# A change to a kernel

A Trainium2 kernel in Tile. Each change is traced through the code before it is run; then its result is given, and at the end why.

## The inputs

From the reference program:

~~~python
D_MODEL = 1024
BATCH = 1
SEQ = 256
DEPTH = 2
N_HEADS = 16
HEAD_DIM = D_MODEL // N_HEADS
D_FF = 4 * D_MODEL
N_MIXERS = 2
N_A_LAYERS = (DEPTH + 1) // 2
N_B_LAYERS = DEPTH // 2
NUM_BUCKETS = 32
MAX_DISTANCE = 128
MOBA_BLOCK = 256
MOBA_TOPK = 3
MOBA_Q_CHUNK = 64
DSA_Q_LORA = 256
DSA_KV_LORA = 256
IDX_HEADS = 8
IDX_DIM = 64
DSA_TOPK_MAX = 256
DSA_Q_CHUNK = 128
DSA_IN_DIM = DSA_Q_LORA + DSA_KV_LORA + IDX_DIM + IDX_HEADS
EPS = 1e-6
NEG = -1e30
N_CONV_LAYERS = DEPTH // 2
N_ATTN_LAYERS = DEPTH - N_CONV_LAYERS
CONV_WIDTH = 3
HEAD_DIM_2 = 64
N_HEADS_2 = D_MODEL // HEAD_DIM_2
BRANCHES = ((128, 1), (512, 4), (2048, 16))
N_BRANCHES = len(BRANCHES)
Q_WIDTH = N_BRANCHES * N_HEADS_2 * HEAD_DIM_2
D_FF_2 = -(-8 * D_MODEL // (3 * 256)) * 256
ROPE_THETA = 10000.0
RMS_EPS = 1e-6
NEG_INF = -1e30
_drawn_inputs = setup_inputs
def setup_inputs(seed=0):
    out = dict(first_inputs(seed))
    for name, value in second_inputs(seed + 1).items():
        if name != "x":
            out[name + "_2"] = value
    return out
def setup_inputs(seed=0):
    import zlib
    import numpy as np
    out = dict(_drawn_inputs(seed))
    spreads = {}
    factors = {}
    for name, (base, spread) in spreads.items():
        noise = np.random.default_rng([zlib.crc32(name.encode()), seed]).standard_normal(out[name].shape)
        drawn = base * np.exp(spread * noise) if base else spread * noise
        out[name] = __import__('jax').numpy.asarray(drawn.astype(out[name].dtype))
    for name, factor in factors.items():
        out[name] = (out[name] * factor).astype(out[name].dtype)
    return out
~~~

## The kernel

This version passes the check below. Parts that the changes do not touch are left out, as marked.

~~~python
import math
from contextlib import ExitStack
import numpy as np
import concourse.bass as bass
from concourse import mybir
from concourse._compat import with_exitstack
from concourse.masks import make_identity
F32 = mybir.dt.float32
F32R = mybir.dt.float32r
BF16 = mybir.dt.bfloat16
I32 = mybir.dt.int32
AF = mybir.ActivationFunctionType
ALU = mybir.AluOpType
AX = mybir.AxisListType
PSUM = bass.MemoryType.PSUM
P = 128
S = 256
D = 1024
KT = D // P
H = 16
NH = 16
CT = 8
CUTS = 4
LINE = 128
TILE_US = 0.327
EPS = 1e-6
NEG = -1e30
FF2 = 2816
GAINS = [
# ... lines 30 to 35 left out
def gain_columns():
    at, n = {}, 0
    for name, i in GAINS:
        at[(name, i)] = n
        n += 2 if name.startswith("dsa_g") else KT
    return at, n
GCOL, NG = gain_columns()
GROWS = [("final_norm", None), ("mix_norm_post_2", 0), ("ffn_norm_post_2", 0), ("mix_norm_post_2", 1), ("ffn_norm_post_2", 1)]
C_MASK = 0
C_FREQ = 768
C_SIGN = 769
C_CAUSAL = 770
NC_KEPT = 770
NC_COLS = 1026
def shape_constants():
    c = np.zeros((P, NC_COLS), np.float32)
    pos = np.arange(S)
    nat = 4 * (pos % 64) + pos // 64
# ... lines 54 to 70 left out
def bucket_onehot():
    dist = 255 - np.arange(383)
    n = np.maximum(dist, 0)
    nf = np.maximum(n, 1).astype(np.float32)
    large = 16 + (np.log(nf / np.float32(16)) / np.float32(math.log(8.0)) * np.float32(16)).astype(np.int32)
    bucket = np.where(n < 16, n, np.minimum(large, 31))
    bucket = np.where(dist < 0, 32, bucket)
    return (np.arange(33)[:, None] == bucket[None, :]).astype(np.float32)
class Stream:
    def __init__(self, tc, pool, dram, plan):
        self.nc, self.pool, self.dram, self.plan = tc.nc, pool, dram, plan
        self.n = 0
        self.chunks = {}
    def ensure(self, c):
# ... lines 85 to 87 left out
        t = self.pool.tile([P, CT * P], F32, tag="wT", name=f"wT{c}", bufs=4)
        h = self.pool.tile([P, CT * P], F32R, tag="wH", name=f"wH{c}", bufs=5)
        lo = self.pool.tile([P, CT * P], F32R, tag="wL", name=f"wL{c}", bufs=5)
        cuts = 2 if c < 2 else 1
        w = CT * P // cuts
        for i in range(cuts):
            at = slice(i * w, (i + 1) * w)
            nc.sync.dma_start(t[:, at], self.dram[c, :, at])
        w = CT * P // max(cuts, CUTS)
        for i in range(max(cuts, CUTS)):
# ... lines 98 to 101 left out
    def take(self, name, r, c, n=1):
        j = self.n % CT
        assert j + n <= CT
        self.ensure(self.n // CT)
        h, lo = self.chunks[self.n // CT]
        for i in range(n):
            self.plan.append((name, r, c + i))
        self.n += n
        at = slice(j * P, (j + n) * P)
        return h[:, at], lo[:, at]
class Result:
    def __init__(self, K):
        self.__dict__["K"] = K
    def __getattr__(self, name):
        self.K.wait(lambda: name in self.__dict__)
        return self.__dict__[name]
class Kernel:
    def __init__(self, ctx, tc, plan, aps, stop=None):
        self.tc, self.nc, self.plan, self.aps, self.stop = tc, tc.nc, plan, aps, stop
        self.cp = ctx.enter_context(tc.tile_pool(name="cp", bufs=1))
        self.wp = ctx.enter_context(tc.tile_pool(name="wp", bufs=1))
        self.sp = ctx.enter_context(tc.tile_pool(name="sp", bufs=1))
        self.psA = ctx.enter_context(tc.tile_pool(name="psA", bufs=2, space=PSUM))
        self.psB = ctx.enter_context(tc.tile_pool(name="psB", bufs=4, space=PSUM))
        self.dp = ctx.enter_context(tc.tile_pool(name="dp", bufs=1, space=bass.MemoryType.DRAM))
        self.W = Stream(tc, self.wp, aps["w"], plan)
        self.sp.tile([P, LINE // 8], F32, name="half")
        self.uid = 0
        self.t, self.tasks = 0.0, []
    def later(self, us, f):
        self.tasks.append((self.t + us, len(self.tasks), f))
    def spent(self, tiles):
        self.t += tiles * TILE_US
        while self.tasks and min(self.tasks)[0] <= self.t:
            self.run_task()
    def run_task(self):
        task = min(self.tasks)
        self.tasks.remove(task)
        with self.tc.issue_after(self.last.ins):
            task[2]()
    def wait(self, ready):
        while not ready():
            self.run_task()
    def name(self, s):
        self.uid += 1
        return f"{s}_{self.uid}"
    def bankA(self):
        return self.psA.tile([P, 1024], F32, tag="A", name=self.name("A"))
    def bankB(self):
        return self.psB.tile([P, 512], F32, tag="B", name=self.name("B"))
    def lt(self, shape, tag, bufs=1, dt=F32):
        return self.lp.tile(shape, dt, tag=tag, name=self.name(tag), bufs=bufs)
    def st(self, shape, tag, bufs=1, dt=F32):
        return self.sp.tile(shape, dt, tag=tag, name=self.name(tag), bufs=bufs)
    def small(self, n, bufs=12):
        return self.st([P, n], f"sm{n}", bufs)
    def mm3(self, out, w, x, start, stop):
        mm = self.nc.tensor.matmul
        (wh, wl), (xh, xl) = w, x
        mm(out, lhsT=wh, rhs=xh, start=start, stop=False, skip_group_check=True)
        mm(out, lhsT=wh, rhs=xl, start=False, stop=False, skip_group_check=True)
        self.last = mm(out, lhsT=wl, rhs=xh, start=False, stop=stop, skip_group_check=True)
    def mm3t(self, out, x, w, start, stop):
        mm = self.nc.tensor.matmul
        (wh, wl), (xh, xl) = w, x
        mm(out, lhsT=xh, rhs=wh, start=start, stop=False, skip_group_check=True)
        mm(out, lhsT=xl, rhs=wh, start=False, stop=False, skip_group_check=True)
        self.last = mm(out, lhsT=xh, rhs=wl, start=False, stop=stop, skip_group_check=True)
    def mm(self, out, lhsT, rhs, start, stop):
        self.nc.tensor.matmul(out, lhsT=lhsT, rhs=rhs, start=start, stop=stop, skip_group_check=True)
    def split_into(self, h, lo, src, scale=None):
        nc = self.nc
        if scale is None:
            nc.scalar.activation(h, src, AF.Copy)
            nc.vector.tensor_tensor(out=lo, in0=src, in1=h, op=ALU.subtract)
        else:
            nc.scalar.activation(h, src, AF.Copy, scale=scale)
            nc.vector.scalar_tensor_tensor(out=lo, in0=src, scalar=scale, in1=h, op0=ALU.mult, op1=ALU.subtract)
    def split(self, src, tag, bufs=1):
        h, lo = self.lt(list(src.shape), tag + "h", bufs, F32R), self.lt(list(src.shape), tag + "l", bufs, F32R)
        self.split_into(h[:], lo[:], src)
        return h, lo
    def gain(self, name, i, k):
        c = GCOL[(name, i)] + k
        return self.g[:, c:c + 1]
    def gcols(self, name, i):
        c = GCOL[(name, i)]
        return self.g[:, c:c + KT]
    def new_X(self):
        return [self.st([P, KT, S + 64], "X" + t, 1, F32R) for t in "hl"]
    def fill_X(self, X, x, gains, ks):
        for k in ks:
            self.split_into(X[0][:, k, 0:S], X[1][:, k, 0:S], x[:, k, :], gains[:, k:k + 1])
    def cols(self, t, n=2):
        return t.unsqueeze(1).to_broadcast([P, n, S])
    def add_squares(self, acc, src, first, scale=None):
        nc = self.nc
        s = acc if first else self.lt([P, 2, S], "sq", 2)
        if scale is None:
            nc.scalar.activation(s, src, AF.Square)
        else:
            for j in range(2):
                nc.scalar.activation(s[:, j, :], src[:, j, :], AF.Square, scale=scale[:, j:j + 1])
        if not first:
            nc.vector.tensor_tensor(out=acc, in0=acc, in1=s, op=ALU.add)
    def sum_squares(self, x, scale=None, permute=False):
        acc = self.lt([P, 2, S], "sqa")
        for b in range(4):
            at = slice(2 * b, 2 * b + 2)
            self.add_squares(acc, x[:, at, :], b == 0, None if scale is None else scale[:, at])
        o = self.lt([P, S], "ss", 2)
        out, a, b = o[:], acc[:, 0, :], acc[:, 1, :]
        if permute:
            out, a, b = self.by_residue(out), self.residues(a), self.residues(b)
        self.nc.vector.tensor_tensor(out=out, in0=a, in1=b, op=ALU.add)
        return o
    def flat(self, t):
        return t.rearrange("p r i -> p (r i)")
    def residues(self, t):
        return t.rearrange("p (i r) -> p r i", r=4)
    def by_residue(self, t):
        return t.rearrange("p (r i) -> p r i", r=4)
    def token_sums(self, ps, parts, offsets, start=True, stop=True):
        n = len(parts) * len(offsets)
        i = 0
        for ss in parts:
            for j, o in enumerate(offsets):
                self.mm(ps[:, j:j + 1], ss[:, o:o + P], self.ones[:, 0:1], start and i == 0, stop and i == n - 1)
                i += 1
    def variance(self, ps, n, width):
        v = self.small(n)
        self.nc.vector.tensor_scalar(v, ps, 1.0 / width, EPS, op0=ALU.mult, op1=ALU.add)
        return v
    def rsqrt(self, v, n):
        s, r = self.small(n), self.small(n)
        self.nc.scalar.activation(s, v, AF.Sqrt)
        self.nc.vector.reciprocal(r, s)
        return r
    def rows_psum(self, r, n, ps):
        for j in range(n):
            self.nc.tensor.transpose(ps[:, j * P:(j + 1) * P], r[:, j:j + 1].to_broadcast([P, P]), self.ident[:])
        return ps[:, 0:n * P]
    def rows(self, r, n, ps):
        o = self.st([P, n * P], f"Rb{n}", 2)
        self.nc.vector.tensor_copy(o, self.rows_psum(r, n, ps))
        return o
    def rms(self, x, us=(3.0, 2.0)):
        out = Result(self)
        ss = self.sum_squares(x)
        def sums():
            ps = self.bankB()
            self.token_sums(ps, [ss], (0, P))
            out.v = self.variance(ps[:, 0:2], 2, D)
            out.rt = self.rsqrt(out.v, 2)
            self.later(us[1], rows)
        def rows():
            out.rb = self.rows(out.rt, 2, self.bankB())
        self.later(us[0], sums)
        return out
    def group_steps(self, ps, tiles, krange):
        krange = list(krange)
        for k in krange:
            for j, (name, c, X) in enumerate(tiles):
                w = self.W.take(name, k, c)
                self.mm3(ps[:, j * S:(j + 1) * S], w, (X[0][:, k, 0:S], X[1][:, k, 0:S]),
                         start=k == krange[0] and j % 2 == 0,
                         stop=k == krange[-1] and (j % 2 == 1 or j == len(tiles) - 1))
            self.spent(len(tiles))
            yield
    def group(self, name, cols, X, krange):
        ps = self.bankA()
        for _ in self.group_steps(ps, [(name, c, X) for c in cols], krange):
            pass
        return ps.rearrange("p (a b) -> p a b", a=4)
    def accum_steps(self, name, accs, ks, first, last, m_outer=False, every=4):
        order = [(i, m) for m in range(KT) for i in range(len(ks))] if m_outer else [(i, m) for i in range(len(ks)) for m in range(KT)]
        for n, (i, m) in enumerate(order):
            k, h, lo = ks[i]
            w = self.W.take(name, k, m)
            self.mm3(accs[m], w, (h, lo), start=first and i == 0 and m % 2 == 0,
                     stop=last and i == len(ks) - 1 and m % 2 == 1)
            if n % every == every - 1:
                self.spent(every)
                yield
    def accum(self, *args, **kw):
        for _ in self.accum_steps(*args, **kw):
            pass
    def accsB(self):
        t = [self.bankB() for _ in range(4)]
        return [t[m // 2][:, (m % 2) * S:(m % 2 + 1) * S] for m in range(KT)], [b.rearrange("p (a b) -> p a b", a=2) for b in t]
    def accsA(self):
        t = [self.bankA() for _ in range(2)]
        return ([t[m // 4][:, (m % 4) * S:(m % 4 + 1) * S] for m in range(KT)],
                [t[b // 2][:, (b % 2) * 512:(b % 2 + 1) * 512].rearrange("p (a b) -> p a b", a=2) for b in range(4)])
    def residual(self, x, banks, gains):
        X = self.new_X()
        for b in range(4):
            at = slice(2 * b, 2 * b + 2)
            self.nc.vector.tensor_tensor(out=x[:, at, :], in0=banks[b], in1=x[:, at, :], op=ALU.add)
            self.fill_X(X, x, gains, (2 * b, 2 * b + 1))
        return X
    def gain_rows(self, *key):
        t = self.lt([P, D], "grow" + key[0])
        self.nc.gpsimd.dma_start(t, self.aps["gr"][GROWS.index(key):GROWS.index(key) + 1, :].to_broadcast([P, D]))
        return t
    def tok_accum(self, name, accs, ks, first, last, ready=None):
        if last:
            ws = {(n, j): self.W.take(name, k, 4 * j, 4) for n, (k, _, _) in enumerate(ks) for j in range(2)}
            order = [(i, j, n) for i in range(2) for j in range(2) for n in range(len(ks))]
            if ready is not None:
                order.sort(key=lambda o: (o[0], o[2]))
        else:
            ws, order = {}, [(i, j, n) for n in range(len(ks)) for j in range(2) for i in range(2)]
        for m, (i, j, n) in enumerate(order):
            k, h, lo = ks[n]
            while ready is not None and not ready(k):
# ... lines 318 to 325 left out
    def accs_tok(self, pool):
        if pool == "B":
            return [[self.bankB() for _ in range(2)] for _ in range(2)]
        t = [self.bankA() for _ in range(2)]
        return [[b[:, 512 * j:512 * j + 512] for j in range(2)] for b in t]
    def post(self, xt, accs, grow, w=None, banks=None, fills=(), done=None, tags=("yg", "sqt"), together=False, by_tile=False):
        nc = self.nc
        for i in range(2):
# ... lines 334 to 336 left out
            def square(j):
                sq = self.lt([P, D], tags[1])[:, 0:512]
                nc.scalar.activation(sq, accs[i][j], AF.Square, accum_out=s[:, j:j + 1])
            def gained(j):
                at = slice(512 * j, 512 * j + 512)
                nc.vector.tensor_tensor(out=yg[:, at], in0=accs[i][j], in1=grow[:, at], op=ALU.mult)
# ... lines 343 to 349 left out
            square(1)
            nc.scalar.activation(sd, s[:, 1:2], AF.Sqrt, scale=1.0 / D, bias=v[:, 0:1])
            nc.vector.reciprocal(r, sd)
            if together:
# ... lines 354 to 357 left out
            for a, b in ((0, 4), (4, 8)) if i == 0 or banks is None else ((0, 1), (1, 4), (4, 8)):
# ... lines 359 to 362 left out
                if banks is not None:
                    for k in range(a, b):
                        nc.tensor.transpose(xb[k][:, i * P:(i + 1) * P], xt[:, i, k * P:(k + 1) * P], self.ident[:])
            if by_tile and fills:
                self.fill_from(xb, *fills[0], slice(i * P, (i + 1) * P))
        for X, gains in fills[1:] if by_tile else fills:
            self.fill_from(xb, X, gains, slice(0, S))
    def fill_from(self, xb, X, gains, at):
        for k in range(KT):
            self.split_into(X[0][:, k, at], X[1][:, k, at], xb[k][:, at], gains[:, k:k + 1])
    def xbanks(self):
        a, b, c = self.bankA(), self.bankB(), self.bankB()
        return [t[:, n * S:(n + 1) * S] for t, m in ((a, 4), (b, 2), (c, 2)) for n in range(m)]
    def xbanksB(self):
        return [t[:, n * S:(n + 1) * S] for t in [self.bankB() for _ in range(4)] for n in range(2)]
    def rms_tok(self, xt, us=(2.0, 2.0)):
        out = Result(self)
        def sums():
            ss = self.small(2)
            for i in range(2):
                j = self.lt([P, D], "yg", 2)
                self.nc.scalar.activation(j, xt[:, i, :], AF.Square, accum_out=ss[:, i:i + 1])
            out.v = self.variance(ss, 2, D)
            out.rt = self.rsqrt(out.v, 2)
            self.later(us[1], rows)
        def rows():
            out.rb = self.rows(out.rt, 2, self.bankB())
        self.later(us[0], sums)
        return out
    def preload(self, func, after):
        t = self.small(1)
        self.nc.scalar.activation(t, after, func, scale=0.0)
    def attend(self, units, bg, pieces, lag=1):
        n = len(units)
        self.heads = {}
        def some(m):
            for _ in range(m):
                next(bg, None)
        def at(i, f):
            if 0 <= i < n:
                getattr(units[i], f)()
        for i in range(n + lag + 2):
            m = pieces(i)
            at(i, "qk")
            at(i - 1, "norm_late")
            at(i, "soft")
            some(m // 2)
            at(i, "norm_early")
            at(i - lag, "tr")
            some(m - m // 2)
            at(i - lag - 1, "pv")
            at(i - lag - 2, "fin")
            self.spent(6)
        for _ in bg:
            pass
    def values(self, *args, **kw):
        for _ in self.values_steps(*args, **kw):
            pass
    def values_steps(self, name, c0, n512, X, dst, scale, offsets=(0, P), kts=KT, place=None, by_tile=0):
        nc = self.nc
        h, lo = X
        for j in range(n512):
            ps = self.bankA()
            order = [(i, k) for k in range(kts) for i in range(2)]
            if j < by_tile:
                order.sort()
            w = {}
            for n, (i, k) in enumerate(order):
                if k not in w:
                    w[k] = self.W.take(name, k, c0 + 4 * j, 4)
                at = slice(offsets[i], offsets[i] + P)
                self.mm3t(ps[:, 512 * i:512 * i + 512], (h[:, k, at], lo[:, k, at]), w[k], start=k == 0, stop=k == kts - 1)
                if n % 2 == 1:
                    self.spent(4)
                    yield
            sc = scale() if callable(scale) else scale
            for i in range(2):
                src = ps[:, 512 * i:512 * i + 512]
                s = sc[:, i:i + 1] if sc is not None else None
                for rows, d in (place(i) if place else [(slice(0, P), dst[:, i, :])]):
                    d = d[rows, 512 * j:512 * j + 512]
                    if s is None:
                        nc.scalar.activation(d, src[rows, :], AF.Copy)
                    else:
                        nc.scalar.activation(d, src[rows, :], AF.Copy, scale=s[rows, :])
    def prologue(self):
        nc, cp, a = self.nc, self.cp, self.aps
        self.ones = cp.tile([P, P], F32, name="ones")
        nc.vector.memset(self.ones, 1.0)
        self.eps = cp.tile([P, 1], F32, name="eps")
        nc.vector.memset(self.eps, EPS)
        self.preload(AF.Sqrt, self.eps)
        x = cp.tile([P, KT, S], F32, name="x")
        self.g = cp.tile([P, NG], F32, name="gains")
        nc.scalar.dma_start(self.g, a["g"])
        for b, e in ((0, 1), (1, 2), (2, 4), (4, 6), (6, 8)):
            nc.sync.dma_start(x[:, b:e, :], a["x"].rearrange("p (k t) -> p k t", k=KT)[:, b:e, :])
            if b < 2:
                self.W.ensure(b)
        self.c = cp.tile([P, NC_KEPT], F32, name="consts")
        self.ident = cp.tile([P, P], F32, name="ident")
        make_identity(nc, self.ident)
        self.identb = cp.tile([P, P], BF16, name="identb")
        nc.vector.tensor_copy(self.identb, self.ident)
        self.gg = cp.tile([P, KT], F32, name="gg")
        nc.vector.tensor_tensor(out=self.gg, in0=self.gcols("final_norm", None), in1=self.gcols("mix_norm_pre_2", 0), op=ALU.mult)
        return x
    def bias_tables(self, bp):
        nc, a = self.nc, self.aps
        nc.sync.dma_start(self.c, a["c"][:, 0:NC_KEPT])
        self.c1 = bp.tile([P, NC_COLS - NC_KEPT], F32, name="consts1")
        nc.sync.dma_start(self.c1, a["c"][:, NC_KEPT:])
        tab = bp.tile([33, LINE // 4], F32, name="tab")[:, 0:NH]
        nc.vector.memset(tab[32:33, :], NEG)
        nc.sync.dma_start(tab[0:32, :], a["tab"])
        u1 = bp.tile([33, 384], F32, name="u1")
        nc.sync.dma_start(u1[:, 0:383], a["u1h"])
        self.later(3.0, lambda: self.bias_lines(bp, tab, u1))
    def bias_lines(self, bp, tab, u1):
        nc = self.nc
        ps = self.bankB()
        self.mm(ps[0:NH, 0:383], tab[:], u1[:, 0:383], True, True)
        us = bp.tile([NH, 384], F32, name="us")
        nc.vector.memset(us[:, 383:384], 0.0)
        nc.vector.tensor_copy(us[:, 0:383], ps[0:NH, 0:383])
        R = 32
        ud = self.dp.tile([NH, R, 384], F32, name="ud")
        nc.gpsimd.dma_start(ud, us.unsqueeze(1).to_broadcast([NH, R, 384]))
        self.bias = bp.tile([P, NH, S], F32, name="bias")
        base = ud[:, :, :]
        for p in range(0, P, R):
            src = bass.AP(tensor=base.tensor, offset=base.offset + P - 1 - p, ap=[[383, R], [R * 384, NH], [1, S]])
            nc.gpsimd.dma_start(self.bias[p:p + R], src)
    def moba(self, x, b1):
        nc = self.nc
        X = self.new_X()
        v = self.lt([P, 2, D], "v")
        steps = self.values_steps("qkv", 16, 2, X, v, lambda: n.rt)
        for k in range(KT):
            self.fill_X(X, x, self.gcols("ln_attn", 0), [k])
            next(steps)
        n = self.rms(x, (0, 2.0))
        self.bias_tables(b1)
        for _ in steps:
            pass
        rb, rb8 = n.rb, self.lt([P, S], "Rb8")
        nc.vector.tensor_scalar(rb8, rb, 0.125, None, op0=ALU.mult)
        OH, OL = self.lt([P, KT, S], "OH", 1, F32R), self.lt([P, KT, S], "OL", 1, F32R)
        qk, done, res = {}, set(), []
        def work():
            for g in range(4):
                ps = self.bankA()
                yield from self.group_steps(ps, [("qkv", c, X) for c in (2 * g, 2 * g + 1, 8 + 2 * g, 9 + 2 * g)], range(KT))
                ps = ps.rearrange("p (a b) -> p a b", a=4)
                q, k = self.lt([P, 2, S], "q", 2), self.lt([P, 2, S], "k", 2)
                nc.vector.tensor_tensor(out=q, in0=ps[:, 0:2, :], in1=self.cols(rb8), op=ALU.mult)
                nc.vector.tensor_tensor(out=k, in0=ps[:, 2:4, :], in1=self.cols(rb), op=ALU.mult)
                for j in range(2):
                    qk[2 * g + j] = (q[:, j, :], k[:, j, :])
            accs, banks = self.accsA()
            res.append(banks)
            for k in range(KT):
                while k not in done:
                    yield
                yield from self.accum_steps("mo", accs, [(k, OH[:, k, :], OL[:, k, :])], k == 0, k == KT - 1)
        bg = work()
        while len(qk) < 2:
            next(bg)
        for _ in range(3):
            next(bg)
        self.attend([Causal(self, hp, qk, v, OH, OL, done) for hp in range(KT)], bg, lambda i: 4 if i < 5 else 2 if i < 8 else 4)
        return self.residual(x, res[0], self.gcols("ln_mlp", 0))
    def mlp(self, x, X, i, next_gains):
        nc = self.nc
        n = self.rms(x)
        accs = banks = None
        before = None
        for g in range(9):
            now = None
            if g < 8:
                ps = self.group(f"up{i}", range(4 * g, 4 * g + 4), X, range(KT))
                r, a = self.lt([P, 4, S], "act", 2), self.lt([P, 4, S], "act2", 2)
                nc.scalar.activation(r, ps, AF.Relu)
                nc.vector.tensor_tensor(out=r, in0=r, in1=self.cols(n.rb, 4), op=ALU.mult)
                nc.scalar.activation(a, r, AF.Square)
                now = (g, *self.split(a[:], "A", bufs=2))
            if before is not None:
                if accs is None:
                    accs, banks = self.accsB()
                gb, h, lo = before
                self.accum(f"dn{i}", accs, [(4 * gb + j, h[:, j, :], lo[:, j, :]) for j in range(4)], gb == 0, gb == 7, m_outer=gb == 7)
            before = now
        return self.residual(x, banks, next_gains)
    def latent(self, ps, rb, gname, tag, c):
        nc = self.nc
        sq = self.lt([P, 2, S], "n" + tag)
        nc.vector.tensor_tensor(out=c, in0=ps[:, 0:2, :], in1=self.cols(rb), op=ALU.mult)
        nc.scalar.activation(sq, c, AF.Square)
        out = Result(self)
        def sums():
            st = self.bankB()
            self.token_sums(st, [sq[:, 0, :], sq[:, 1, :]], (0, P))
            rc = self.rsqrt(self.variance(st[:, 0:2], 2, 256), 2)
            self.later(1.5, lambda: rows(rc))
        def rows(rc):
            r = self.rows_psum(rc, 2, self.bankB())
            n = self.lt([P, 2, S], "n" + tag)
            nc.vector.tensor_tensor(out=n, in0=r.unsqueeze(1).to_broadcast([P, 2, S]), in1=c, op=ALU.mult)
            h, lo = self.lt([P, 2, S], "h" + tag, 1, F32R), self.lt([P, 2, S], "l" + tag, 1, F32R)
            for j in range(2):
                self.split_into(h[:, j, :], lo[:, j, :], n[:, j, :], self.gain(gname, 0, j))
            out.hl = (h, lo)
        self.later(2.0, sums)
        return out
    def dsa(self, x, X):
        nc = self.nc
        n = self.rms(x, (2.5, 1.5))
        c = self.lt([P, 4, S], "OH")
        psi = self.bankA()
        for _ in self.group_steps(psi, [("win", 4, X)], range(KT)):
            pass
        psq = self.group("win", (0, 1), X, range(KT))
        CQ = self.latent(psq, n.rb, "dsa_g_q", "q", c[:, 0:2, :])
        kw = self.lt([72, S], "kw")
        nc.vector.tensor_tensor(out=kw, in0=psi[0:72, 0:S], in1=n.rb[0:72, :], op=ALU.mult)
        psk = self.bankA()
        steps = self.group_steps(psk, [("win", 2, X), ("win", 3, X)], range(KT))
        for _ in range(2):
            next(steps)
        kidx = self.lt([P, S], "kidx")
        nc.vector.tensor_copy(kidx[0:64, :], kw[0:64, :])
        widx = self.lt([P, 4, 8], "widx")[:, 0:2, :]
        pb = self.bankB()
        self.mm(pb[64:128, 0:S], self.ident[0:64, 0:64], kw[0:64, :], True, True)
        nc.vector.tensor_copy(kidx[64:128, :], pb[64:128, 0:S])
        pb = self.bankB()
        for i in range(2):
            nc.tensor.transpose(pb[:, 8 * i:8 * i + 8], kw[64:72, i * P:(i + 1) * P], self.ident[64:72, 64:72])
        nc.vector.tensor_scalar(widx.rearrange("p a b -> p (a b)"), pb[:, 0:16], 8 ** -0.5 * 64 ** -0.5, None, op0=ALU.mult)
        next(steps)
        next(steps)
        ps = self.group("qi", range(4), CQ.hl, range(2))
        qi = self.lt([P, 4, S], "OL")
        nc.scalar.activation(qi, ps, AF.Copy)
        for _ in steps:
            pass
        CK = self.latent(psk.rearrange("p (a b) -> p a b", a=4), n.rb, "dsa_g_kv", "k", c[:, 2:4, :])
        kf, qf, v = self.lt([P, KT, S], "kf"), self.lt([P, KT, S], "qf"), self.lt([P, 2, D], "v")
        qk, done, res = {}, set(), []
        def keys(g):
            ps = self.bankA()
            yield from self.group_steps(ps, [("uk", c, CK.hl) for c in range(4 * g, 4 * g + 4)], range(2))
            nc.scalar.activation(kf[:, 4 * g:4 * g + 4, :], ps.rearrange("p (a b) -> p a b", a=4), AF.Copy)
            for hp in range(4 * g, 4 * g + 4):
                qk[hp] = (qf[:, hp, :], kf[:, hp, :])
        def queries(g):
            ps = self.bankA()
            yield from self.group_steps(ps, [("uq", c, CQ.hl) for c in range(4 * g, 4 * g + 4)], range(2))
            nc.scalar.activation(qf[:, 4 * g:4 * g + 4, :], ps.rearrange("p (a b) -> p a b", a=4), AF.Copy, scale=0.125)
        def first():
            yield from queries(0)
            yield from keys(0)
            yield from self.values_steps("uv", 0, 2, CK.hl, v, None, kts=2)
        def work():
            yield from queries(1)
            yield from keys(1)
            accs, banks = self.accsA()
            res.append(banks)
            for k in range(KT):
                while k not in done:
                    yield
                yield from self.accum_steps("do", accs, [(k, OH[:, k, :], OL[:, k, :])], k == 0, k == KT - 1)
        bg = first()
        sel = self.select_keys(qi, kidx, widx, bg)
        self.all(bg)
        OH, OL = self.lt([P, KT, S], "OH", 1, F32R), self.lt([P, KT, S], "OL", 1, F32R)
        bg = work()
        for _ in range(2):
            next(bg)
        self.attend([Causal(self, hp, qk, v, OH, OL, done, sel) for hp in range(KT)], bg, lambda i: 2 if i < 2 else 0 if i < 4 else 2, 2)
        return self.residual(x, res[0], self.gcols("ln_mlp", 1))
    def select_keys(self, qi, kidx, widx, bg):
        nc = self.nc
        sel = self.lt([P, P + S], "sel", 1, BF16)
        sc = [None, None]
        for i in range(2):
            nk = P * (i + 1)
            per = 512 // nk
            for e in range(2):
                for t0 in range(0, 4, per):
                    pb = self.bankB()
                    rows = slice(64 * e, 64 * e + 64)
                    for j in range(per):
                        self.mm(pb[:, j * nk:(j + 1) * nk], qi[rows, t0 + j, i * P:(i + 1) * P], kidx[rows, 0:nk], j == 0, j == per - 1)
                    next(bg, None)
                    rel = self.lt([P, 512], "rel", 2)
                    nc.scalar.activation(rel, pb, AF.Relu)
                    for j in range(per):
                        hd = 2 * (t0 + j) + e
                        n = self.lt([P, nk], f"sc{i}", 2)
                        prev = sc[i] if sc[i] is not None else self.c1[:, C_CAUSAL - NC_KEPT + S - nk:C_CAUSAL - NC_KEPT + S]
                        nc.vector.scalar_tensor_tensor(out=n, in0=rel[:, j * nk:(j + 1) * nk], scalar=widx[:, i, hd:hd + 1], in1=prev, op0=ALU.mult, op1=ALU.add)
                        sc[i] = n
        for r in range(8):
            for i in range(2):
                nk = P * (i + 1)
                m8 = self.small(8)
                nc.vector.max(out=m8, in_=sc[i])
                n = self.lt([P, nk], f"sc{i}", 2)
                nc.vector.match_replace(out=n, in_to_replace=m8, in_values=sc[i], imm_value=-3e38)
                sc[i] = n
        for i in range(2):
            nk = P * (i + 1)
            nc.vector.tensor_scalar(sel[:, i * P:i * P + nk], sc[i], -2e38, NEG, op0=ALU.is_gt, op1=ALU.mult)
        return sel
    def conv(self, x, X):
        nc = self.nc
        g1 = self.gcols("final_norm", None)
        n = Result(self)
        grow, prow = self.gain_rows("final_norm", None), self.gain_rows("mix_norm_post_2", 0)
        ss = self.sum_squares(x, None, True)
        ss2 = self.sum_squares(x, g1, True)
        xp = self.lt([P, KT, S], "xp")
        for k in range(KT):
            nc.scalar.activation(self.by_residue(xp[:, k, :]), self.residues(x[:, k, :]), AF.Copy)
        self.xt = self.b2.tile([P, 2, D], F32, name="xt")
        def sums():
            ps = self.bankB()
            self.token_sums(ps, [ss], (0, P))
            v1 = self.variance(ps[:, 0:2], 2, D)
            w = self.small(2)
            nc.vector.tensor_scalar(w, v1, EPS, None, op0=ALU.mult)
            ps = self.bankB()
            self.token_sums(ps, [ss2], (0, P))
            n.v = self.small(2)
            nc.vector.scalar_tensor_tensor(out=n.v, in0=ps[:, 0:2], scalar=1.0 / D, in1=w, op0=ALU.mult, op1=ALU.add)
            r0 = self.small(2)
            nc.vector.reciprocal(r0, n.v)
            r1 = self.rsqrt(v1, 2)
            def rows():
                n.r2 = self.lt([P, S], "r2")
                nc.vector.tensor_copy(self.residues(n.r2), self.by_residue(self.rows_psum(r0, 2, self.bankB())))
                for i in range(2):
                    self.later(3.0 + 2 * i, lambda i=i: turn(i))
            def turn(i):
                for j in range(2):
                    b = self.bankB()
                    for k in range(4):
                        nc.tensor.transpose(b[:, k * P:(k + 1) * P], xp[:, 4 * j + k, i * P:(i + 1) * P], self.ident[:])
                    at = slice(512 * j, 512 * j + 512)
                    nc.vector.scalar_tensor_tensor(out=self.xt[:, i, at], in0=b, scalar=r1[:, i:i + 1], in1=grow[:, at], op0=ALU.mult, op1=ALU.mult)
            n.w = self.small(2)
            nc.vector.tensor_scalar(n.w, n.v, EPS, None, op0=ALU.mult)
            self.later(2.0, rows)
        self.later(5.0, sums)
        accs = None
        waiting = []
        for j in range(KT + 2):
            if j < KT:
                ps = self.group("cin", [8 + j, 16 + j, j], X, range(KT))
                t, u, a, z = (self.lt([P, S], f"cv{i}", 2) for i in range(4))
                nc.vector.tensor_tensor(out=t, in0=ps[:, 1, :], in1=n.r2, op=ALU.mult)
                nc.vector.tensor_tensor(out=u, in0=ps[:, 0, :], in1=t, op=ALU.mult)
                nc.scalar.activation(a, u, AF.Copy, scale=self.gain("conv_w_2", 2, j))
                nc.vector.scalar_tensor_tensor(out=a[:, 1:S], in0=u[:, 0:S - 1], scalar=self.gain("conv_w_2", 1, j), in1=a[:, 1:S], op0=ALU.mult, op1=ALU.add)
                nc.vector.scalar_tensor_tensor(out=a[:, 2:S], in0=u[:, 0:S - 2], scalar=self.gain("conv_w_2", 0, j), in1=a[:, 2:S], op0=ALU.mult, op1=ALU.add)
                zi = nc.vector.tensor_tensor(out=z, in0=ps[:, 2, :], in1=a, op=ALU.mult)
                waiting.append((j, *(self.flat(t) for t in self.split(self.residues(z[:]), "Z", bufs=4))))
                if j == 3:
                    with self.tc.issue_after(zi.ins):
                        self.rope_tables()
                if j == KT - 1:
                    self.preload(AF.Sqrt, z[:, 0:1])
            if 2 <= j < KT or j == KT + 1:
                if accs is None:
                    accs = self.accs_tok("B")
                n_ = 2 if j > KT else 1
                self.all(self.tok_accum("cout", accs, waiting[:n_], j == 2, j > KT))
                waiting = waiting[n_:]
        X = self.new_X()
        self.post(self.xt, accs, prow, n.w, self.xbanks, [(X, self.gcols("ffn_norm_pre_2", 0))])
        return X
    def all(self, steps):
        for _ in steps:
            pass
    def ffn(self, xt, X, i, XQ=None):
        nc = self.nc
        n = self.rms_tok(xt)
        grow = self.gain_rows("ffn_norm_post_2", i)
        accs = None
        before = None
        for g in range(12):
            now = None
            if g < 11:
                ps = self.group(f"gu{i}", [2 * g, 2 * g + 1, 22 + 2 * g, 23 + 2 * g], X, range(KT))
                t, s, a = (self.lt([P, 2, S], f"f{j}", 2) for j in range(3))
                nc.vector.tensor_tensor(out=t, in0=ps[:, 0:2, :], in1=self.cols(n.rb), op=ALU.mult)
                nc.scalar.activation(s, t, AF.Silu)
                nc.vector.tensor_tensor(out=a, in0=ps[:, 2:4, :], in1=s, op=ALU.mult)
                now = (g, *self.split(a[:], "F", bufs=2))
                if g == 10:
                    self.preload(AF.Sqrt, s[:, 0, 0:1])
            if before is not None:
                if accs is None:
                    accs = self.accs_tok("B")
                gb, fh, fl = before
                self.all(self.tok_accum(f"gd{i}", accs, [(2 * gb + j, fh[:, j, :], fl[:, j, :]) for j in range(2)], gb == 0, gb == 10))
            before = now
        w = self.small(2)
# ... lines 772 to 775 left out
        X = self.new_X()
        self.post(xt, accs, grow, w, self.xbanks, [(X, self.gcols("kv_norm_2", None)), (XQ, self.gcols("mix_norm_pre_2", 1))], by_tile=True)
        return X
    def rope_tables(self):
        nc, bp = self.nc, self.lp
        pi = bp.tile([P, S], I32, name="posi")
        nc.gpsimd.dma_start(pi, self.aps["pos"].to_broadcast([P, S]))
        pf = bp.tile([P, S], F32, name="posf")
        nc.vector.tensor_copy(pf, pi)
        ang = bp.tile([P, S], F32, name="ang")
        nc.vector.tensor_scalar(ang, pf, self.c[:, C_FREQ:C_FREQ + 1], None, op0=ALU.mult)
        k = bp.tile([P, S], F32, name="turns")
# ... lines 788 to 800 left out
        self.ct = self.cp.tile([P, 2, S], F32, name="ct")
        self.sn = self.cp.tile([P, 2, S], F32, name="sn")
        sin, cos = self.sn[:, 1, :], self.ct[:, 1, :]
        t = bp.tile([P, S], F32, name="angs")
# ... lines 805 to 807 left out
        c = bp.tile([P, S], F32, name="angc")
        nc.vector.tensor_scalar(c, ang, math.pi / 2, None, op0=ALU.add)
        w = bp.tile([P, S], F32, name="wrap")
# ... lines 811 to 814 left out
    def dilated(self, xt, XK, XQ):
# ... lines 816 to 821 left out
        def sums():
            ss = self.small(2)
            for i in range(2):
                j = self.lt([P, D], "raw", 4)
                nc.scalar.activation(j, xt[:, i, :], AF.Square, accum_out=ss[:, i:i + 1])
            n.rt = self.rsqrt(self.variance(ss, 2, D), 2)
            self.later(2.0, rows)
        def rows():
            ps = self.rows_psum(n.rt, 2, self.bankB())
# ... lines 831 to 838 left out
            for t in (ct, sn):
                nc.vector.tensor_tensor(out=t[:, 1, :], in0=t[:, 1, :], in1=rb[:, 0:S], op=ALU.mult)
                nc.vector.tensor_scalar(t[:, 0, :], t[:, 1, :], 0.125, None, op0=ALU.mult)
        self.later(6.0, sums)
        v0, v12 = self.lt([P, 2, D], "v0"), self.lt([P, 4, D], "v12")
        lo_, hi_ = slice(0, 64), slice(64, P)
        self.values("kv", 24, 2, XK, v0, lambda: n.rt, by_tile=1)
        self.values("kv", 32, 2, XK, None, n.rt, place=lambda i: [(lo_, v12[:, 2 * i, :]), (hi_, v12[:, 2 * i + 1, :])])
        self.values("kv", 40, 2, XK, None, lambda: n.rs, offsets=(64, 192), place=lambda i: [(lo_, v12[:, 2 * i + 1, :]), (hi_, v12[:, (2 * i + 2) % 4, :])])
        OH, OL = self.lt([P, KT, S], "OH", 1, F32R), self.lt([P, KT, S], "OL", 1, F32R)
        qk, done, res = {}, set(), []
        def work():
            for g in range(4):
                for tiles in ([(0, 2 * g), (1, 2 * g)], [(2, 2 * g), (2, 2 * g + 1)], [(0, 2 * g + 1), (1, 2 * g + 1)]):
# ... lines 853 to 857 left out
                    for q in range(4):
                        nc.sync.dma_start(sw[32 * q:32 * q + 32], raw[32 * (q ^ 1):32 * (q ^ 1) + 32])
                    rawv, swv = (t.rearrange("p (a b) c -> p a b c", a=2) for t in (raw, sw))
                    nc.vector.tensor_tensor(out=rawv, in0=rawv, in1=ct.unsqueeze(2).to_broadcast([P, 2, 2, S]), op=ALU.mult)
                    nc.vector.tensor_tensor(out=swv, in0=swv, in1=sn.unsqueeze(2).to_broadcast([P, 2, 2, S]), op=ALU.mult)
                    nc.vector.tensor_tensor(out=raw, in0=raw, in1=sw, op=ALU.add)
                    for j in range(2):
# ... lines 865 to 867 left out
            for k in range(KT - 1):
                ks = [k] if k < KT - 2 else [k, k + 1]
                yield from self.tok_accum("wo2", accs, [(k, OH[:, k, :], OL[:, k, :]) for k in ks], k == 0, k == KT - 2, lambda k: k in done)
        bg = work()
        for _ in range(24):
            next(bg)
        units = [Dilated(self, u // 2, u % 2, qk, v0, v12, OH, OL, done) for u in range(H)]
        self.attend(units, bg, lambda i: 6 if i < 12 else 3 if i < 13 else 2 - i % 2 if i < 16 else 4)
        self.preload(AF.Sqrt, units[-1].p[1][:, 0:1])
        X = self.new_X()
        self.post(xt, res[0], grow, None, self.xbanksB, [(X, self.gcols("ffn_norm_pre_2", 1))], tags=("raw", "sw"), together=True)
        return X
    def output(self, x):
        for b in range(4):
            at = slice(2 * b, 2 * b + 2)
            self.nc.sync.dma_start(self.aps["out"].rearrange("p (k t) -> p k t", k=KT)[:, at, :], x[:, at, :])
    def output_part(self, i, j):
        at = slice(512 * j, 512 * j + 512)
        self.nc.sync.dma_start(self.aps["out"].rearrange("p (i d) -> p i d", i=2)[:, i, at], self.xt[:, i, at])
    def layer(self, f, *args):
        with self.tc.tile_pool(name=self.name("lp"), bufs=1) as self.lp:
            return f(*args)
    def run(self):
        tc, stop = self.tc, self.stop
        x = self.x0 = self.prologue()
        with tc.tile_pool(name="b1", bufs=1) as b1:
            X = self.layer(self.moba, x, b1)
            if stop == 1: return self.output(x)
            X = self.layer(self.mlp, x, X, 0, self.gcols("ln_attn", 1))
            if stop == 2: return self.output(x)
            X = self.layer(self.dsa, x, X)
        if stop == 3: return self.output(x)
        X = self.layer(self.mlp, x, X, 1, self.gg)
        if stop == 4: return self.output(x)
        with tc.tile_pool(name="b2", bufs=1) as self.b2:
            X = self.layer(self.conv, x, X)
            with tc.tile_pool(name="qp", bufs=1) as qp:
                XQ = [qp.tile([P, KT, S], F32R, name="XQ" + t) for t in "hl"]
                X = self.layer(self.ffn, self.xt, X, 0, XQ)
                X = self.layer(self.dilated, self.xt, X, XQ)
            self.layer(self.ffn, self.xt, X, 1)
class Attention:
    def __init__(self, K, hp, qk, OH, OL, done):
        self.K, self.hp, self.qk_, self.OH, self.OL, self.done = K, hp, qk, OH, OL, done
    def half(self, t, e):
        return t[64 * e:64 * e + 64]
    def soft_part(self, lg, p, bias, l):
        nc, K = self.K.nc, self.K
        mx = K.small(1)
        nc.vector.tensor_tensor_reduce(out=p, in0=lg, in1=bias, scale=-1.0, scalar=3e38, op0=ALU.add, op1=ALU.min, accum_out=mx)
        nc.scalar.activation(p, p, AF.Exp, scale=-1.0, bias=mx, accum_out=l)
    def norm_early(self):
        pass
    def norm_late(self):
        pass
    def norm(self, eng):
        nc, K = self.K.nc, self.K
        n = len(self.parts)
        r = K.lt([P, 2, n], "ar", 4)
        nc.vector.reciprocal(r, self.l)
        for e in range(2):
            for j, at in enumerate(self.parts):
                eng.tensor_scalar(self.p[e][:, at], self.p[e][:, at], r[:, e, j:j + 1], None, op0=ALU.mult)
    def turned(self, e):
        K = self.K
        pt = K.bankB()
        for b in range(3):
            K.nc.tensor.transpose(pt[:, b * P:(b + 1) * P], self.p[e][:, b * P:(b + 1) * P], K.ident[:])
        return pt[:, 0:3 * P]
    def fin(self):
        if self.last:
            self.done.add(self.hp)
    def pv(self):
        if not self.last:
            return
        K = self.K
        b = K.bankB()
        self.products(b, self.pts())
        K.split_into(self.OH[:, self.hp, :], self.OL[:, self.hp, :], b[:, 0:S])
class Causal(Attention):
    last = True
    parts = (slice(0, P), slice(P, P + S))
    def __init__(self, K, hp, qk, v, OH, OL, done, sel=None):
        super().__init__(K, hp, qk, OH, OL, done)
        self.v, self.sel = v, sel
    def qk(self):
        K = self.K
        q, k = self.qk_[self.hp]
        self.lg = [K.bankB() for _ in range(2)]
        for i, (to, of, nk) in enumerate(((slice(0, P), slice(0, P), P), (slice(P, P + S), slice(P, S), S))):
            for e in range(2):
                K.mm(self.lg[e][:, to], self.half(q, e)[:, of], self.half(k, e)[:, 0:nk], i == 0, i == 1 and self.sel is None)
        if self.sel is not None:
            with K.tc.issue_after(K.last.ins):
                for e in range(2):
                    K.mm(self.lg[e][:, 0:P + S], K.identb[:], self.sel[:], False, True)
    def soft(self):
        K = self.K
        self.p, self.l = [K.lt([P, P + S], "pr", 6) for _ in range(2)], K.lt([P, 2, 2], "al", 4)
        for e in range(2):
            for i, at in enumerate(self.parts):
                self.soft_part(self.lg[e][:, at], self.p[e][:, at], K.bias[:, 2 * self.hp + e, P * (1 - i):S], self.l[:, e, i:i + 1])
    def norm_late(self):
        self.norm(self.K.nc.vector)
    def tr(self):
        K = self.K
        self.pt = []
        for e in range(2):
            t = K.lt([P, 3 * P], "ptS", 4)
            K.nc.vector.tensor_copy(t, self.turned(e))
            self.pt.append(t)
    def pts(self):
        return self.pt
    def products(self, b, pts):
        K = self.K
        for kt, at in ((0, slice(0, S)), (1, slice(P, S))):
            for e in range(2):
                f = 64 * (2 * self.hp + e)
                K.mm(b[64 * e:64 * e + 64, at], self.v[:, kt, f:f + 64], pts[e][:, 0:S] if kt == 0 else pts[e][:, S:S + P], kt == 0, kt == 1)
class Dilated(Attention):
    parts = (slice(0, 384),)
    def __init__(self, K, hp, i, qk, v0, v12, OH, OL, done):
        super().__init__(K, hp, qk, OH, OL, done)
        self.i, self.v0, self.v12 = i, v0, v12
        self.last = i == 1
# ... lines 993 to 1005 left out
    def soft(self):
        K, i = self.K, self.i
        self.p, self.l = [K.lt([P, 384], "pr", 4) for _ in range(2)], K.lt([P, 2, 1], "al", 4)
        for e in range(2):
            self.soft_part(self.lg[e][:, 0:384], self.p[e][:], K.c[:, C_MASK + 384 * i:C_MASK + 384 * i + 384], self.l[:, e, :])
    def norm_early(self):
        self.norm(self.K.nc.gpsimd)
    def tr(self):
        K, i = self.K, self.i
        s = K.heads.setdefault(self.hp, {})
        for e in range(2):
            if e not in s:
                s[e] = K.lt([P, 3, S], "ptS", 3)
            K.nc.vector.tensor_copy(s[e][:, :, i * P:(i + 1) * P], self.turned(e).rearrange("p (a b) -> p a b", a=3))
    def pts(self):
        return self.K.heads[self.hp]
    def products(self, b, pts):
        K = self.K
        for kt in range(2):
            for e in range(2):
                f = 64 * (2 * self.hp + e)
                K.mm(b[64 * e:64 * e + 64, 0:S], self.v0[:, kt, f:f + 64], pts[e][:, kt, :], kt == 0, False)
        for c in range(4):
            for e in range(2):
                f = 64 * (2 * self.hp + e)
                K.mm(b[64 * e:64 * e + 64, 64 * c:64 * c + 64], self.v12[:, c, f:f + 64], pts[e][:, 2, 64 * c:64 * c + 64], False, c == 3)
@with_exitstack
def emit(ctx, tc, plan, aps, stop=None):
    k = Kernel(ctx, tc, plan, aps, stop)
    k.run()
def matrices(inputs):
# ... lines 1037 to 1052 left out
def pack(inputs, plan):
    m = matrices(inputs)
    n = -(-len(plan) // CT)
    w = np.zeros((n, P, CT * P), np.float32)
    for j, key in enumerate(plan):
        if key is not None:
            name, r, c = key
# ... lines 1060 to 1070 left out
    return {
        "w": w,
        "x": np.ascontiguousarray(x.T.reshape(KT, P, S).transpose(1, 0, 2).reshape(P, KT * S)),
        "g": np.ascontiguousarray(np.concatenate(cols, 1)),
        "tab": np.ascontiguousarray(inputs["rel_bias"]),
        "pos": np.ascontiguousarray(pos.reshape(64, 4).T.reshape(1, S)),
        "gr": np.stack([np.asarray(inputs[n]) if i is None else np.asarray(inputs[n])[i] for n, i in GROWS]),
        "c": shape_constants(),
        "u1h": bucket_onehot(),
    }
SHAPES = {
    "x": ((P, KT * S), F32), "g": ((P, NG), F32), "gr": ((len(GROWS), D), F32), "tab": ((32, NH), F32), "pos": ((1, S), I32),
    "c": ((P, NC_COLS), F32), "u1h": ((33, 383), F32),
}
def build(tc, nc, n_chunks, stop=None):
    plan = []
    aps = {"w": nc.dram_tensor("in_w", (n_chunks, P, CT * P), F32, kind="ExternalInput").ap()}
    for name, (shape, dt) in SHAPES.items():
        aps[name] = nc.dram_tensor(f"in_{name}", shape, dt, kind="ExternalInput").ap()
    aps["out"] = nc.dram_tensor("out_0_dram", (P, KT * S), F32, kind="ExternalOutput").ap()
    emit(tc, plan, aps, stop)
    return plan
def unpack(o, stop=9):
    o = np.asarray(o)
    if stop < 9:
        o = o.reshape(P, KT, S).transpose(1, 0, 2).reshape(D, S).T
    else:
        o = o.reshape(2, 64, 2, D).transpose(1, 2, 0, 3)
    return np.ascontiguousarray(o.reshape(1, S, D))
N_CHUNKS = 424
def kernel(**inputs):
    import concourse.bacc as _bacc
    import concourse.tile as _tile
    from concourse.bass_utils import run_bass_kernel_spmd as _run
    nc = _bacc.Bacc("TRN2", target_bir_lowering=False, num_devices=1)
    with _tile.TileContext(nc) as tc:
        plan = build(tc, nc, N_CHUNKS)
    arrays = {f"in_{k}": a for k, a in pack(inputs, plan).items()}
    r = _run(nc, [arrays], core_ids=[0])
    return unpack(r.results[0]["out_0_dram"])
~~~

## The check

Each version is built for the chip and then run in the instruction-level simulator with its race detector on. The run must end, and the outputs must be finite and agree with the reference within bounds. A version can fail by a data race, a semaphore race, a deadlock, NaN or inf, wrong values, a read of memory that it has not written, or a refusal by the build. The simulator fills memory that was never written with NaN and refuses most reads of bytes that still belong to an earlier tile. Tile gives a tile its slot at its first write; tiles of one tag take their slots in the order in which the code first writes them, while other ready work may be reordered; a deadlock over slots is found when the kernel is built. The race detector takes semaphore waits and drains, with what follows from them, as order. Queue order serves between TensorE's matmuls and transposes, except in the row-tile case below; on another engine it does not order a compute instruction's write after an earlier compute instruction's read, whatever the distance. It also counts as data races, when nothing orders them, two engines on one PSUM bank and 32-partition quadrant, reads included; two matmuls from different row tiles of one tiling mode into one bank and quadrant; and two Pool instructions in which different Q7 cores both read or both write the same 16 partitions, the cores being counted from each operand's start partition. A wait on an engine's compute instruction covers its earlier compute instructions. Most reads of SBUF or PSUM bytes last written under another tensor's name are refused, padding included.

## Change 1, to the kernel above

~~~diff
--- before.py
+++ after.py
@@ -469,14 +469,13 @@
         return x
     def bias_tables(self, bp):
         nc, a = self.nc, self.aps
-        nc.sync.dma_start(self.c, a["c"][:, 0:NC_KEPT])
-        self.c1 = bp.tile([P, NC_COLS - NC_KEPT], F32, name="consts1")
-        nc.sync.dma_start(self.c1, a["c"][:, NC_KEPT:])
         tab = bp.tile([33, LINE // 4], F32, name="tab")[:, 0:NH]
         nc.vector.memset(tab[32:33, :], NEG)
-        nc.sync.dma_start(tab[0:32, :], a["tab"])
+        nc.gpsimd.dma_start(tab[0:32, :], a["tab"])
         u1 = bp.tile([33, 384], F32, name="u1")
-        nc.sync.dma_start(u1[:, 0:383], a["u1h"])
+        nc.gpsimd.dma_start(u1[:, 0:383], a["u1h"])
+        self.bias = bp.tile([P, NH, S], F32, name="bias")
+        self.c1 = bp.tile([P, NC_COLS - NC_KEPT], F32, name="consts1")
         self.later(3.0, lambda: self.bias_lines(bp, tab, u1))
     def bias_lines(self, bp, tab, u1):
         nc = self.nc
@@ -486,15 +485,19 @@
         nc.vector.memset(us[:, 383:384], 0.0)
         nc.vector.tensor_copy(us[:, 0:383], ps[0:NH, 0:383])
         R = 32
-        ud = self.dp.tile([NH, R, 384], F32, name="ud")
-        nc.gpsimd.dma_start(ud, us.unsqueeze(1).to_broadcast([NH, R, 384]))
-        self.bias = bp.tile([P, NH, S], F32, name="bias")
+        u0, ud = self.dp.tile([NH, 384], F32, name="u0"), self.dp.tile([R, NH, 384], F32, name="ud")
+        nc.gpsimd.dma_start(u0, us)
+        nc.gpsimd.dma_start(ud, u0.unsqueeze(0).to_broadcast([R, NH, 384]))
         base = ud[:, :, :]
-        for p in range(0, P, R):
-            src = bass.AP(tensor=base.tensor, offset=base.offset + P - 1 - p, ap=[[383, R], [R * 384, NH], [1, S]])
-            nc.gpsimd.dma_start(self.bias[p:p + R], src)
+        def some(h, n):
+            for p in range(0, P, R):
+                src = bass.AP(tensor=base.tensor, offset=base.offset + h * 384 + P - 1 - p, ap=[[NH * 384 - 1, R], [384, n], [1, S]])
+                nc.sync.dma_start(self.bias[p:p + R, h:h + n], src)
+        for i, us in enumerate((21.0, 35.0, 45.0, 55.0)):
+            self.later(us, lambda i=i: some(4 * i, 4))
     def moba(self, x, b1):
         nc = self.nc
+        self.bias_tables(b1)
         X = self.new_X()
         v = self.lt([P, 2, D], "v")
         steps = self.values_steps("qkv", 16, 2, X, v, lambda: n.rt)
@@ -502,7 +505,6 @@
             self.fill_X(X, x, self.gcols("ln_attn", 0), [k])
             next(steps)
         n = self.rms(x, (0, 2.0))
-        self.bias_tables(b1)
         for _ in steps:
             pass
         rb, rb8 = n.rb, self.lt([P, S], "Rb8")
@@ -577,6 +579,7 @@
     def dsa(self, x, X):
         nc = self.nc
         n = self.rms(x, (2.5, 1.5))
+        nc.sync.dma_start(self.c1, self.aps["c"][:, NC_KEPT:])
         c = self.lt([P, 4, S], "OH")
         psi = self.bankA()
         for _ in self.group_steps(psi, [("win", 4, X)], range(KT)):
@@ -678,6 +681,7 @@
     def conv(self, x, X):
         nc = self.nc
         g1 = self.gcols("final_norm", None)
+        nc.sync.dma_start(self.c, self.aps["c"][:, 0:NC_KEPT])
         n = Result(self)
         grow, prow = self.gain_rows("final_norm", None), self.gain_rows("mix_norm_post_2", 0)
         ss = self.sum_squares(x, None, True)
~~~

### Trace

1. The hunks, in the diff's order.
 - `bias_tables`: the loads of `self.c` and `self.c1` leave it. `tab` and `u1` move from `nc.sync` to `nc.gpsimd`. `self.bias` [128,16,256] and `self.c1` [128,256] are made here, unwritten.
 - `bias_lines`: DRAM tile `ud` becomes [32,16,384], and a new DRAM tile `u0` [16,384] stands before it. Four SP DMAs per task, in four tasks at +21, +35, +45 and +55, fill `self.bias` four heads at a time.
 - `moba`: `self.bias_tables(b1)` moves from after `rms` to the top.
 - `dsa`: an SP DMA fills `self.c1`.
 - `conv`: an SP DMA fills `self.c`.

2. Who writes `tab` and `u1` before the matmul in `bias_lines`? The memset writes row 32 of `tab`, the GpSimd DMA rows 0 to 31, and `u1[:, 0:383]` is loaded whole; the matmul reads columns 0:383 only. Plain DMAs are legal on the GpSimd queue. Tile carries the dependency from both DMAs to the matmul.

3. When does `bias_lines` run, and does `self.last` exist by then? It is queued at t=0 for 3.0. `values_steps` calls `self.spent(4)`, 1.308, after each k. After k=0 t=1.308, after k=1 2.616, after k=2 3.924, and there the task runs. `mm3t` has already set `self.last`, so `issue_after(self.last.ins)` has an instruction. The bias matmul takes a B bank while the values sums sit in an A bank; the vector copy frees the bank. Its predecessors are matmuls of k≤2, so `fill_X` for k=3 is not among its waits. No cycle results.

4. Does rebinding `us` in `for i, us in enumerate(...)` spoil the SBUF tile? `nc.gpsimd.dma_start(u0, us)` is traced before the loop, and `some` does not name `us`. The lambda binds `i=i`. Name shadowing does no harm here.

5. The data path: `us` column 383 is cleared and 0:383 copied, so all of `u0` is written. `u0.unsqueeze(0).to_broadcast([R, NH, 384])` has the shape of `ud`, [32,16,384]. A DRAM-to-DRAM DMA with a repeated source is allowed; the Trainium skill forbids repeating destination elements only, on its DMA page. That page also says two DMAs on one queue are not ordered without a completion wait; here `u0` and `ud` are pool tiles, so Tile sees read after write on each and supplies the semaphores.

6. Is the new hand-made source right? Element (r,k,s) sits at `h*384 + 127 - p + r*6143 + k*384 + s`, that is r*6144 + (h+k)*384 + (127-p-r+s): row r, head h+k, column 127-p-r+s.
 The old pattern had r*383 + head*12288 + 127-p+s in [16,32,384]: the same column.
 First trip p=0, r=0, s=255: column 382. Last p=96, r=31, s=0: column 0. Largest head 12+3=15. Every column lies in 0..382, inside the written rows, and each partition p+r gets 127-(p+r)+s as before. The destination `self.bias[p:p+R, h:h+n]` is [32,4,256], partitions from dim 0, matching the source. Descriptor counts are far below the HWDGE limit.

7. Are the bias writes traced before the reads? This is the sharpest question, since a task that ran late would leave `soft` reading an unwritten head. The tasks are queued at t=3.924, so they fall at 24.924, 38.924, 48.924 and 58.924.
 The values phase is 64 tiles: t=20.928. In `work`, each yield of `group_steps` adds 1.308. `while len(qk) < 2` takes nine: the ninth sets qk[0], qk[1], then runs k=0 of g=1, t=32.7. Three more give 36.624. Heads 0 to 3 were written at the yield that reached 26.16.

8. `attend` runs with m=4 for i<5: four yields, 5.232, plus `self.spent(6)`, 1.962, so 7.194 per trip. The remaining group yields are 4+8+8=20, just five trips.
 - `soft(0)` at 36.624 and `soft(1)` at 43.818 read heads 0 to 3: written.
 - `soft(2)` at 51.012 reads heads 4, 5: the task of 38.924 ran in trip 0.
 - `soft(4)` at 65.4 reads heads 8, 9: the 48.924 task has run in trip 1.
 - `soft(6)` after 72.594 reads heads 12, 13: the 58.924 task has run in trip 3.
 Every write precedes its read in trace order, so each read waits for the DMA that wrote it. `dsa` reads the same tile later, with `b1` still open.

9. Can two tasks tie in `min(self.tasks)` and compare lambdas? The four have distinct times and indices 0 to 3; `sums` from `rms` is (10.464, 4) and `rows` is at 12.464. No tie. `n.rt` in `scale()` forces the smallest task, which is `sums`, as wanted.

10. Could the SP queue jam, with bias DMAs among the weight loads? A bias DMA waits on `ud`, which hangs on `tab`, `u1`, the matmul, the vector copy and two GpSimd DMAs; none of them needs a weight chunk later than k=2. `issue_after` binds only instructions on the engine of `ins`, TensorE, and `some` emits none. The weight chunks ahead free their slots through matmuls that do not read `self.bias`, up to the attention, whose needed heads are issued earlier. The chain is acyclic.

11. `self.c1`: its first use is `prev` in `select_keys`, slice `0 + S - nk : S`, within 256 columns. The DMA at the top of `dsa` writes all 256 and precedes it. `b1` closes only after `dsa`, so the slot is valid; no other tile carries the name "consts1".

12. `self.c`: printed readers are `rope_tables` (`C_FREQ`, called at j==3 inside `conv`) and `Dilated.soft` (`C_MASK`), both traced after the DMA at the top of `conv`. `Causal` uses only `K.bias` and `self.sel`. Parts of `rope_tables` and `dilated` are left out, but both run after that load. Its slot is in `cp`, open throughout.

13. Slots and space: the tiles of `b1` and `cp` keep their sizes and one buffer each. `u0` and `ud` bear different names in `dp`, which is DRAM, as `XQh` and `XQl` do in `qp` with one buffer. No SBUF growth. The order of `self.W.take` calls does not change, since no task takes weights, so the plan and packed weights agree.

14. Weighing: no fault was met. The riskiest new access is `soft` reading the later heads of `self.bias`, closed by the arithmetic for `for i, us in enumerate((21.0, 35.0, 45.0, 55.0))` against 51.012, 65.4 and 72.594. What stays open is how the builder handles the new DRAM tile and its broadcast. The forecast is that the version passes.

Verdict before the run: it passes the check (chance of passing: 91 in 100).

### Result

The version passed the check. It also gave the right result on a Trainium2 chip.

## Why change 1 passed

A near version read memory that it had not written, or went out of bounds:

~~~text
RuntimeError: Attempt to read data for sbuf tensor bias_134 (id: 23) accessed memory that's uninitialized
~~~

From that version to this one:

~~~diff
--- before.py
+++ after.py
@@ -494,5 +494,5 @@
                 src = bass.AP(tensor=base.tensor, offset=base.offset + h * 384 + P - 1 - p, ap=[[NH * 384 - 1, R], [384, n], [1, S]])
                 nc.sync.dma_start(self.bias[p:p + R, h:h + n], src)
-        for i, us in enumerate((33.0, 45.0, 53.0, 61.0)):
+        for i, us in enumerate((21.0, 35.0, 45.0, 55.0)):
             self.later(us, lambda i=i: some(4 * i, 4))
     def moba(self, x, b1):
~~~

The place where it could most easily break is the first read of `self.bias`. Tasks run as `self.t` passes their time, or sooner where a wait on a `Result` takes the earliest one, which here never reaches a bias task; and Tile orders a read only after writes traced before it.

`bias_lines` runs at 3.924, so `(21.0, 35.0, 45.0, 55.0)` gives due times 24.924, 38.924, 48.924 and 58.924. The value tiles end at 20.928; twelve `work` yields of 1.308 bring `attend` to 36.624. `soft(0)` comes before any `spent` in trip 0. The first task ran at 26.16, so heads 0 to 3 are written.

The near line `(33.0, 45.0, 53.0, 61.0)` makes the first task due at 36.924, past 36.624. `soft(0)` was therefore traced before the write, which matches "accessed memory that's uninitialized" on `bias_134`; the message does not name the read, so `soft(0)` is the likely one. The other near tasks would still have been in time: 48.924 runs at 49.05, before 51.012; 56.924 before 65.4; 64.924 by 65.4.

The rule comes from the code's task clock together with the check's refusal of unwritten reads. The shifted source pattern also holds: columns stay in 0 to 382.

The trace in hindsight. The forecast was right. Steps 7 and 8 decided it; their times recount, with 26.16 before 36.624.

Step 14 is false in "The riskiest new access is `soft` reading the later heads". The smallest margin is at heads 0 to 3: 36.624 less 26.16 is 10.464. Heads 4 to 7 have 51.012 less 39.24, or 11.772, and heads 8 to 11 have 65.4 less 49.05, or 16.35. The near version failed at that first group.

Step 12 rested partly on left-out lines of `rope_tables` and `dilated`. The pass settles that doubt for the simulator, and step 14's doubt about the DRAM broadcast; the chip run gave the right result too.

To carry over. When writes of a tile are moved into tasks due on an estimated clock, compute each due time and the clock at the first read of each part, the earliest read first, and check that the write is traced before it.
